# A change to a kernel

A Trainium2 kernel in raw Bass. Each change is traced through the code before it is run; then its result is given, and at the end why.

## The inputs

From the reference program:

~~~python
D_MODEL = 1024
BATCH = 1
SEQ = 256
DEPTH = 1
DEC_BATCH = 8
DEC_SEQ = 4
PAST_LEN = 1024
PAGE_SIZE = 128
M_HEADS = 4
M_DH = D_MODEL // 8
M_WIDTH = M_HEADS * M_DH
M_CHUNK = 64
A_HEADS = 8
A_KV = 2
A_HPG = A_HEADS // A_KV
A_DH = 64
A_WIDTH = A_HEADS * A_DH
CMP_STRIDE = 16
CMP_LEN = 2 * CMP_STRIDE
SEL_LEN = 64
N_SEL = 16
WINDOW = 512
Q_BLOCK = 128
SEL_Q_BLOCK = 64
ROPE_THETA = 500000.0
ROT_DIM = A_DH // 4
ATT_SCALE = A_DH ** -0.5
N_EXPERTS = 32
TOP_K = 4
D_EXPERT = D_MODEL
SWIGLU_LIMIT = 7.0
SWIGLU_ALPHA = 1.702
MOE_BLOCK = 128
EPS = 1e-6
IN_SIZES = (M_WIDTH, M_WIDTH, M_WIDTH, M_WIDTH, M_HEADS, M_HEADS, A_WIDTH, 6 * A_KV * A_DH, 3 * A_HEADS, D_MODEL, D_MODEL)
N_IN = 4 * M_WIDTH + 2 * M_HEADS + A_WIDTH + 6 * A_KV * A_DH + 3 * A_HEADS + 2 * D_MODEL
F_GATE_OFF = 4 * M_WIDTH + M_HEADS
kernel_name = 'hybrid_mlstm_nsa_moe_adaln_step'
~~~

The reference program's inputs, by name, type and shape:

~~~text
x_prompt: float32 [1, 256, 1024]
x_sample: float32 [8, 4, 1024]
cache_nsa_kv: float32 [1, 80, 128, 4, 2, 64]
state_win_kv: float32 [1, 8, 512, 2, 2, 64]
state_mlstm_C: float32 [1, 8, 4, 128, 128]
state_mlstm_n: float32 [1, 8, 4, 128]
state_mlstm_m: float32 [1, 8, 4]
page_table: int32 [8, 8]
c_prompt: float32 [1, 1024]
c_sample: float32 [8, 1024]
w_ada: float32 [1, 1024, 6144]
b_ada: float32 [1, 6144]
g_mix: float32 [1, 1024]
g_ffn: float32 [1, 1024]
w_in: float32 [1, 1024, 5408]
b_in: float32 [1, 5408]
q_norm_g: float32 [1, 64]
k_norm_g: float32 [1, 3, 64]
cmp_pe_k: float32 [1, 32, 64]
cmp_pe_v: float32 [1, 32, 64]
cmp_w_k: float32 [1, 32, 64, 64]
cmp_w_v: float32 [1, 32, 64, 64]
w_up_m: float32 [1, 512, 1024]
w_up_a: float32 [1, 512, 1024]
w_out: float32 [1, 1024, 1024]
w_router: float32 [1, 1024, 32]
b_router: float32 [1, 32]
w_gu: float32 [1, 32, 1024, 2048]
b_gu: float32 [1, 32, 2048]
w_dn: float32 [1, 32, 1024, 1024]
b_dn: float32 [1, 32, 1024]
~~~

## The kernel

This version passes the check below. Parts that the changes do not touch are left out, as marked.

~~~python
import numpy as np
import concourse.bass as bass
from concourse import mybir
from contextlib import ExitStack
F32 = mybir.dt.float32
BF16 = mybir.dt.bfloat16
I32 = mybir.dt.int32
U32 = mybir.dt.uint32
ALU = mybir.AluOpType
ACT = mybir.ActivationFunctionType
AX = mybir.AxisListType
P = 128
D = 1024
SEQ = 256
DB, DT = 8, 4
NTOK = SEQ + DB * DT
TILES = [(0, 128), (128, 128), (256, 32)]
PAST = 1024
PAGE = 128
MH, MD = 4, 128
# ... lines 21 to 25 left out
NEXP, TOPK = 32, 4
CAP = 64
OVER = (NTOK * TOPK + NEXP * (CAP - 1)) // CAP - NEXP
# ... lines 29 to 40 left out
def constants():
# ... lines 42 to 51 left out
    for b in range(DB):
        sel[1 + b, SEQ + b * DT:SEQ + (b + 1) * DT] = 1
    t["sel"] = sel
    pos = np.concatenate([np.arange(SEQ), PAST + np.tile(np.arange(DT), DB)]).astype(np.float32)
# ... lines 56 to 60 left out
    oh = np.zeros((P, MH * P))
    for h in range(MH):
        oh[h, h * P:(h + 1) * P] = 1
    t["head_row"] = oh
    r = np.arange(DB * DT)
    same = (r[:, None] // DT == r[None, :] // DT) & (r[:, None] <= r[None, :])
    m = np.full((P, DB * DT), NEG)
    m[:DB * DT] = np.where(same, 0.0, NEG)
    t["sample_t"] = m
    m = np.zeros((P, DB))
    m[r, r // DT] = 1
# ... lines 72 to 78 left out
    combo, j, tt = i // 32, (i % 32) // DT, i % DT
    used = i % 32 < HPG * DT
    g = (combo[:, None] == combo[None, :]) & (tt[:, None] == tt[None, :]) & used[:, None] & used[None, :]
    t["head_sum"] = g.astype(float)
    m = np.full((P, 4, DB * DT), 0.0)
    for rnd in range(4):
        b = 2 * rnd + combo // 2
        ok = (r[None, :] // DT == b[:, None]) & (r[None, :] % DT <= tt[:, None])
# ... lines 87 to 98 left out
    t["slot"] = np.tile(np.concatenate([np.arange(1, CAP + 1)] * 2), (P, 1))
# ... lines 100 to 105 left out
    cols, at = {}, 0
# ... lines 107 to 112 left out
        self.eng, self.own, self.sem, self.count = eng, own, sem, {}
# ... lines 114 to 118 left out
def program(nc, a, outs):
    _, CC = constants()
    ncols = max(e for _, e in CC.values())
    (y_prompt, y_sample, kv_prompt, kv_sample, win_prompt, win_sample,
     C_prompt, n_prompt, m_prompt, C_sample, n_sample, m_sample) = outs
    ctx = ExitStack()
    with ctx:
# ... lines 126 to 128 left out
        def sem(name):
            if name not in names:
                names[name] = ctx.enter_context(nc.semaphore(name))
            return names[name]
        mod_dram = nc.dram_tensor("mod_rows", [1 + DB * DT, 6 * D], F32).ap()
        gate_dram = nc.dram_tensor("branch_gates", [DB * DT, AH * 3], F32).ap()
        C = sb("const_tables", [P, ncols])
        x = sb("x_rows", [P, 3, D])
        ARENA = 47180
        arena = sb("arena", [P, ARENA])
# ... lines 139 to 141 left out
        at = [NW * WORDS]
        def take(*shape, dt=F32):
# ... lines 144 to 147 left out
            v = arena[:, at[0]:at[0] + words]
# ... lines 149 to 157 left out
        slots = [arena[:, n * WORDS:(n + 1) * WORDS] for n in range(NW + 2)]
# ... lines 159 to 209 left out
        def chunk_of(tag):
            kind, n = tag[0:2]
            if kind == "ada":
                rows = slice(tag[2] * 512, tag[2] * 512 + 512)
                return kt_(A["w_ada"][0][rows, n * D:(n + 1) * D])
# ... lines 215 to 224 left out
        chunk_at = {c[0]: n for n, c in enumerate(chunks)}
# ... lines 226 to 236 left out
        at[0] = AFTER_MQ
# ... lines 238 to 267 left out
        at[0] = HEADS
# ... lines 269 to 271 left out
        ptc = arena[:, qn.offset:qn.offset + 8 * P].rearrange("p (a b) -> p a b", a=8)
# ... lines 273 to 288 left out
        at[0] = oT.offset
# ... lines 290 to 295 left out
        assert at[0] <= w2.offset
        krow = arena[:, oT.offset:oT.offset + 768].rearrange("p (a b) -> p a b", a=2)
        at[0] = GATES
        crow = take(D)
        ctmp = take(D)
# ... lines 301 to 303 left out
        sqs = arena[:, mq.offset:mq.offset + D]
        gffn = arena[:, mq.offset + 4 * NTOK:mq.offset + 4 * NTOK + D]
        at[0] = ARENA - 16 * NTOK
        gT = take(16, NTOK)
        mod = arena[:, gT.offset:gT.offset + 4 * D]
        KEPT = ARENA - 16 * NTOK - 348
        assert HEADS_END <= KEPT, (HEADS_END, KEPT)
        at[0] = KEPT
# ... lines 312 to 318 left out
        at[0] = 0
# ... lines 320 to 333 left out
        at[0] = hT.offset
        wn_even = take(2, 4, 256)
        at[0] = BASE
# ... lines 337 to 360 left out
        def quarters(w):
            return [(c0, min(P, w - c0)) for c0 in range(0, w, P)]
        def cols_of(lo, n):
            return b_in[lo:lo + n * P].rearrange("(a p) -> a p", p=P)
        def bc(v, n):
            return v.partition_broadcast(n)
        NEAR = CC["eps"][1]
        first = [(crow[0:1, :], A["c_prompt"]), (crow[1:9, :], A["c_sample"]), (C[:, 0:NEAR], A["tables"][:, 0:NEAR])]
        rows_in = [(x[:, 0, :], A["x_prompt"][0][0:128]), (x[:, 1, :], A["x_prompt"][0][128:256]),
                   (x[0:32, 2, :], A["x_sample"].rearrange("b t d -> (b t) d"))]
        small = [(rows85[0:8, :], cols_of(0, 8)), (rows85[8:12, :], cols_of(1536, 4)),
                 (rows85[12:28, :], cols_of(3360, 16)),
                 (rows85[28:29, 0:64], A["k_norm_g"][0][0:1]), (rows85[28:29, 64:128], A["k_norm_g"][0][0:1]),
                 (rows85[29:45, :], A["cmp_pe_k"][0].rearrange("(a r) d -> a (r d)", r=2)),
                 (rows85[45:61, :], A["cmp_pe_v"][0].rearrange("(a r) d -> a (r d)", r=2)),
                 (rows85[61:69, :], A["g_mix"][0].rearrange("(a p) -> a p", p=P)),
                 (rows85[69:85, :], A["b_ada"][0][0:2 * D].rearrange("(a p) -> a p", p=P)),
                 (gffn[0:9, :], bc(A["g_ffn"][0], 9)),
                 (mod[0:9, :], bc(A["b_ada"][0][2 * D:], 9))]
        row_bias = [(rowbias[:, 0:512], bc(b_in[1024:1536], P)), (rowbias[:, 512:ZN], bc(b_in[2048:3360], P))]
        further = [(C[:, NEAR:], A["tables"][:, NEAR:])]
        for kind, name in enumerate(("cmp_w_k", "cmp_w_v")):
            src = A[name][0].rearrange("(h u r) d e -> r h d u e", h=2, r=2)
            for par in range(2):
                for half in range(2):
                    further.append((w2[par * DH:(par + 1) * DH, kind, :, half * DH:(half + 1) * DH], src[par, half]))
        L1_FIRST, L1_SMALL = len(first), len(small)
        def view_at(v_, *shape):
            o = v_.offset
            n = int(np.prod(shape))
            w_ = arena[:, o:o + n]
            return w_.rearrange("p (a b) -> p a b", a=shape[0]) if len(shape) == 2 else w_
        merged = gT[:, 0:8, :]
        at[0] = BASE
        squares = take(D)
        h2 = take(3, D)
        scale2 = take(2, D)
        shift2 = take(2, D)
# ... lines 399 to 404 stand in the diff
        assert at[0] <= BASE
        at[0] = 5 * WORDS
        bparts = take(3, D, dt=BF16)
        assert at[0] <= oT.offset
        mixed = arena[:, 38400 - 512:38400]
        assert h2T.offset + 8 * NTOK <= 38400 - 512
        ORDER = (2, 0, 1)
        at[0] = 38400
        wr = take(8, NEXP)
        brt = take(NEXP)
        ss2 = take(3)
        L = take(3, NEXP)
        EL = take(3, NEXP)
        m8 = take(3, 8)
        i8 = take(3, 8, dt=U32)
        i8f = take(3, 8)
        pick = take(4, NEXP)
        ssa = take(4)
        picked = take(3, NEXP)
        cnt = take(NEXP)
        ov = take(NEXP)
        ove = take(NEXP)
        ovs = take(NEXP)
        tmp32 = take(OVER * NEXP)
        tmp32b = take(OVER * NEXP)
        rnd64 = take(OVER)
        slot_of_tok = take(3, NBLK + 2)
        gate_of_tok = take(3, NBLK + 2)
        assert at[0] <= 41000, at[0]
        at[0] = 41000
        bias3 = take(3 * D, dt=BF16)
        assert at[0] <= gT.offset
        at[0] = gT.offset + 8 * NTOK
# ... lines 438 to 443 left out
        eslots = [arena[:, n * WORDS:(n + 1) * WORDS] for n in range(NE)]
        at[0] = NE * WORDS
        xr = take(512)
        xT = take(8, CAP)
# ... lines 448 to 450 left out
        assert at[0] <= h2.offset, at[0]
        at[0] = after_small
        actT = take(4, 2 * CAP)
        yb = take(512)
        oh = take(3, CAP)
        goh = take(3, 2 * CAP)
        GT = take(NTOK)
        bsel_gu = take(CAP, dt=BF16)
        bsel_dn = take(CAP, dt=BF16)
        assert at[0] <= ARENA, at[0]
        cb = arena[:, scale2.offset:scale2.offset + D].rearrange("p (a b) -> p a b", a=2)
        fin = arena[:, scale2.offset:scale2.offset + 3 * D].rearrange("p (a b) -> p a b", a=3)
        ROUNDS_OVER = -(-NTOK // CAP) - 1
        def ebank(k):
            return (bank_v + bank_s)[k]
        block = ctx.enter_context(nc.Block())
        def pe_late(pe, mm, tr, col_chunk, used):
# ... lines 468 to 487 left out
            def turn_rows(k, half):
# ... lines 489 to 492 left out
                for j in range(4):
                    last = tr(b[:, j * n:(j + 1) * n], h2[0:n, i, (4 * half + j) * P:(4 * half + j + 1) * P])
# ... lines 495 to 505 left out
                    filled("v", last)
            def place(k):
                i = ORDER[k]
                n = TILES[i][1]
                b = fill(pe, "v", ("place", i))
                for j in ORDER[:k]:
                    mm(b[0:n, 0:NEXP], K("ones", TILES[j][1], 0, n), picked[0:TILES[j][1], j, :], j == ORDER[0], False)
                pe.wait_ge(sem("picked_ready"), k + 1)
                filled("v", mm(b[0:n, 0:NEXP], K("upto", n, 0, n), picked[0:n, i, :], k == 0, True))
            for half in range(2):
                for i in (2, 0):
                    out_half(i, half)
            pe.wait_ge(sem("router_loaded"), 32)
            turn_rows(0, 0)
            turn_rows(0, 1)
            route(0, 0)
            route(0, 1)
            out_half(1, 0)
            turn_rows(1, 0)
            turn_rows(1, 1)
            out_half(1, 1)
            place(0)
            route(1, 0)
            route(1, 1)
            turn_rows(2, 0)
            turn_rows(2, 1)
            place(1)
            route(2, 0)
            route(2, 1)
            place(2)
            W = eslots
            def beside(bank, half):
# ... lines 538 to 546 stand in the diff
                    c = j // per * per * P + j % per
                    last = tr(ebank(bank)[:, j * P:(j + 1) * P], rows[:, c:c + (P - 1) * per + 1:per])
# ... lines 549 to 554 stand in the diff
                return last
            def pe_block(e):
                pe.wait_ge(sem("rows_turned"), e + 1)
                pe.wait_ge(sem("gu_bias_ready"), e + 1)
                pe.wait_ge(sem("gu_drained"), e + 1)
                for q in range(2):
                    for c in range(2):
                        b0 = q * D + c * 512
                        mm(beside(q, c), bsel_gu[0:96, :], bias3[0:96, b0:b0 + 512], True, False)
                for k in range(4):
                    pe.wait_ge(sem(f"expert_weights_{k}"), 16 * e + 16)
                    w = W[k].rearrange("p (t n) -> p t n", t=2)
                    for t in range(2):
                        for q in range(2):
                            for c in range(2):
                                last = mm(beside(q, c), xT[:, 2 * k + t, :], w[:, t, q * D + c * 512:q * D + (c + 1) * 512], False, k == 3 and t == 1)
                    last.then_inc(sem("gu_filled"), 1)
                pe.wait_ge(sem("rows_copied"), e + 1)
                gather(e + 2)
                pe.wait_ge(sem("act_ready"), e + 1)
                pe.wait_ge(sem("spread_turned"), e + 1)
                turn(6, ub, 4).then_inc(sem("act_turning"), 1)
                pe.wait_ge(sem("rows_copied"), e + 2)
                turn(7, xr, 2).then_inc(sem("rows_turning"), 1)
                pe.wait_ge(sem("y_drained"), e + 1)
                pe.wait_ge(sem("dn_bias_ready"), e + 1)
                for half in range(2):
                    b0 = 2 * D + half * 512
                    mm(beside(4, half), bsel_dn[0:96, :], bias3[0:96, b0:b0 + 512], True, False)
                pe.wait_ge(sem("act_turned"), e + 1)
                for c in range(2):
                    pe.wait_ge(sem(f"expert_weights_{4 + c}"), 16 * e + 16)
                    w = W[4 + c].rearrange("p (t n) -> p t n", t=4)
                    for j in range(4):
                        for half in range(2):
                            last = mm(beside(4, half), actT[:, j, c * CAP:(c + 1) * CAP], w[:, j, half * 512:half * 512 + 512],
                                      False, c == 1 and j == 3)
                        if j % 2 and 2 * c + j // 2 < 3:
                            i = 2 * c + j // 2
                            pe.wait_ge(sem("sum_drained"), 3 * e + i + 1)
# ... lines 595 to 599 left out
                for i, (o, n) in enumerate(TILES):
                    last = tr(ebank(6)[:, o:o + n], goh[0:n, i, :])
# ... lines 602 to 605 left out
            for i, (o, n) in enumerate(TILES):
# ... lines 607 to 612 left out
            for i in range(3):
                combine(2 * i, i).then_inc(sem("tail_filled"), 1)
# ... lines 615 to 654 left out
        def ve_late(ve, v, got, copy, tt, ts, stt, red, recip):
# ... lines 656 to 669 left out
            def residual(i, half):
                o, n = TILES[i]
                hs = slice(half * 512, half * 512 + 512)
                b = got(("mix", half, i))
                if i < 2:
                    tt(mixed[0:n, :], b[0:n, :], gate1[0:n, 0, hs], mul, VD)
                else:
                    for j in range(4):
                        c0 = half * 512 + j * P
                        tt(mixed[0:n, j * P:(j + 1) * P], b[32 * j:32 * j + n, 0:P], gate1[0:n, 1, c0:c0 + P], mul, VD if j == 3 else None)
                tt(x[0:n, i, hs], x[0:n, i, hs], mixed[0:n, :], add, "x_mixed")
                tt(h2[0:n, i, hs], x[0:n, i, hs], scale2[0:n, i // 2, hs], mul)
            def rows2(k):
                i = ORDER[k]
                n = TILES[i][1]
                ve.wait_ge(sem("rms"), 4 + k)
                recip(ss2[0:n, i:i + 1], ss2[0:n, i:i + 1])
                for half in range(2):
                    hs = slice(half * 512, (half + 1) * 512)
                    stt(h2[0:n, i, hs], h2[0:n, i, hs], ss2[0:n, i:i + 1], shift2[0:n, i // 2, hs], mul, add, "h2_rows")
            def choose(k):
                i = ORDER[k]
                n = TILES[i][1]
                b = got(("router", i))
                if k == 0:
                    ve.wait_ge(sem("router_loaded"), 32)
                l_ = L[0:n, i, :]
                tt(l_, b[0:n, 0:NEXP], brt[0:n, :], add, VD)
                v(ve.max(m8[0:n, i, :], l_))
                v(ve.max_index(i8[0:n, i, :], m8[0:n, i, :], l_))
                copy(i8f[0:n, i, :], i8[0:n, i, :])
                four = [n, TOPK, NEXP]
                tt(pick[0:n], K("expert", n).unsqueeze(1).to_broadcast(four), i8f[0:n, i, 0:TOPK].unsqueeze(2).to_broadcast(four), ALU.is_equal)
                red(picked[0:n, i, :], pick[0:n].rearrange("p k e -> p e k"), add, "picked_ready")
            T0 = slot_of_tok[:, :, 0:NEXP]
            def placed(k):
                i = ORDER[k]
# ... lines 707 to 712 stand in the diff
            residual(0, 0)
            bias_part(1)
# ... lines 715 to 720 stand in the diff
            residual(0, 1)
            choose(0)
            rows2(1)
            residual(1, 0)
            residual(1, 1)
            placed(0)
            rows2(2)
            choose(1)
            placed(1)
            choose(2)
            for i, (o, n) in enumerate(TILES):
                ts(ss2[0:n, i:i + 1], m8[0:n, i, 0:1], -1.0, mul, name="top_negated")
            placed(2)
            def spread_rows(e):
                return ve.tensor_tensor(oh, K("slot", P, 0, CAP).unsqueeze(1).to_broadcast([P, 3, CAP]),
                                        slot_of_tok[:, :, bass.ds(e, 1)].to_broadcast([P, 3, CAP]), ALU.is_equal)
            def gated_rows(e):
                for i in range(3):
                    last = ve.scalar_tensor_tensor(out=goh[:, i, :], in0=K("slot"), scalar=slot_of_tok[:, i, bass.ds(e, 1)],
                                                   in1=gate_of_tok[:, i, bass.ds(e, 1)].to_broadcast([P, 2 * CAP]),
                                                   op0=ALU.is_equal, op1=mul)
                return last
            v(spread_rows(0), "spread_ready")
            b = got("count")
            copy(cnt, b[:, 0:NEXP], VD)
            for name in ("gu_drained", "y_drained", "sum_drained"):
                ve.nop().then_inc(sem(name), 1)
            def select(dst, e):
                return ve.tensor_scalar(dst[0:96, :], ohx[0:96, bass.ds(e, 1)].to_broadcast([96, CAP]), 1.0, None, mul)
            v(select(bsel_gu, 0), "gu_bias_ready")
            v(select(bsel_dn, 0), "dn_bias_ready")
            ve.wait_ge(sem("gate_exp"), 3)
            G0 = gate_of_tok[:, :, 0:NEXP]
            for i, (o, n) in enumerate(TILES):
                tt(EL[0:n, i, :], EL[0:n, i, :], picked[0:n, i, :], mul)
            red(ssa[:, 0:3], EL, add)
            for i, (o, n) in enumerate(TILES):
# ... lines 758 to 762 left out
            def over_blocks():
                ts(ov, cnt, float(CAP), ALU.is_gt)
                for j in range(2, ROUNDS_OVER + 1):
                    ts(ovs, cnt, float(CAP * j), ALU.is_gt)
# ... lines 767 to 773 left out
                tt(o3(tmp32), o3(tmp32), o3(tmp32b), mul)
                copy(over_n[:, 0:1], ove[:, NEXP - 1:NEXP])
            def over_experts():
                tt(o3(tmp32b), o3(tmp32), K("expert").unsqueeze(1).to_broadcast(full), mul)
                red(bfi, o3(tmp32b), add)
                copy(over_e, bfi, "over_known")
                ts(ohx[0:96, NEXP:NBLK], bfi[0:96, :], K("expert_mod", 96), ALU.is_equal)
                tt(o3(tmp32b), o3(tmp32), ovs.unsqueeze(1).to_broadcast(full), mul)
                red(rnd64, o3(tmp32b), add)
                tt(rnd64, K("over_id"), rnd64, sub)
                ts(rnd64, rnd64, float(CAP), mul, float(CAP), add)
            def over_rows(i):
                tt(o3(tmp32b), o3(tmp32), slot_of_tok[:, i, 0:NEXP].unsqueeze(1).to_broadcast(full), mul)
                red(slot_of_tok[:, i, NEXP:NBLK], o3(tmp32b), add)
                tt(slot_of_tok[:, i, NEXP:NBLK], slot_of_tok[:, i, NEXP:NBLK], rnd64, sub)
                tt(o3(tmp32b), o3(tmp32), gate_of_tok[:, i, 0:NEXP].unsqueeze(1).to_broadcast(full), mul)
                red(gate_of_tok[:, i, NEXP:NBLK], o3(tmp32b), add)
            ve.wait_ge(sem("rows_filled"), 1)
            v(spread_rows(1), "spread_ready")
            def ve_block(e):
                ve.wait_ge(sem("gu_filled"), 4 * e + 4)
                ve.tensor_scalar(gbuf, ebank(0)[:, :], 7.0, None, mn).then_inc(sem("g_ready"), 1)
                ve.tensor_scalar(ub, ebank(1)[:, :], 7.0, -7.0, mn, mx).then_inc(sem("gu_drained"), 1)
                ve.wait_ge(sem("g_ready"), e + 1)
                ve.wait_ge(sem("gu_drained"), e + 2)
                ve.scalar_tensor_tensor(out=ub, in0=ub, scalar=1.0, in1=gbuf, op0=add, op1=mul).then_inc(sem("gu_product"), 1)
                ve.wait_ge(sem("gu_product"), e + 1)
                ve.wait_ge(sem("sigmoid_ready"), e + 1)
                ve.tensor_tensor(ub, ub, sgb, mul).then_inc(sem("act_ready"), 1)
                select(bsel_gu, e + 1).then_inc(sem("gu_bias_ready"), 1)
                ve.wait_ge(sem("rows_filled"), e + 2)
# ... lines 805 to 810 stand in the diff
                    ve.wait_ge(sem("sum_drained"), 3 * e + i + 2)
                    for half in range(2):
                        hs = slice(half * 512, half * 512 + 512)
                        ins = ve.tensor_tensor(x[0:n, i, hs], x[0:n, i, hs], cb[0:n, half, :], add)
                    ins.then_inc(sem("sum_added"), 1)
                    ve.wait_ge(sem("sum_added"), 3 * e + i + 1)
                ve.wait_ge(sem("dn_filled"), 2 * e + 1)
# ... lines 818 to 824 stand in the diff
            over_experts()
            for i in range(3):
                ve_block(2 + i)
# ... lines 828 to 842 stand in the diff
            def rms2(k):
                i = ORDER[k]
                n = TILES[i][1]
                if k < 2:
                    se.wait_ge(sem("x_mixed"), k + 3)
                    act(squares[0:n, :], x[0:n, i, :], ACT.Square, accum_out=ss2[0:n, i:i + 1])
                    act(ss2[0:n, i:i + 1], ss2[0:n, i:i + 1], ACT.Sqrt, "rms", bias=K("eps", n), scale=1.0 / D)
                    return
                se.wait_ge(sem("x_mixed"), 2 * k + 1)
                act(squares[0:n, 0:512], x[0:n, i, 0:512], ACT.Square, accum_out=ssa[0:n, 3:4])
                act(ssa[0:n, 3:4], ssa[0:n, 3:4], ACT.Identity, bias=K("eps", n), scale=1.0 / D)
                se.wait_ge(sem("x_mixed"), 2 * k + 2)
                act(squares[0:n, 512:], x[0:n, i, 512:], ACT.Square, accum_out=ss2[0:n, i:i + 1])
                act(ss2[0:n, i:i + 1], ss2[0:n, i:i + 1], ACT.Sqrt, "rms", bias=ssa[0:n, 3:4], scale=1.0 / D)
            def rows2_turned(k):
                i = ORDER[k]
                o, n = TILES[i]
                for half in range(2):
                    b = got(("h2T", i, half))
                    act(h2T[:, 4 * half:4 * half + 4, o:o + n], b[:, 0:4 * n].rearrange("p (j n) -> p j n", j=4), ACT.Copy, SD)
            rms2(0)
            rows2_turned(0)
            rms2(1)
            rows2_turned(1)
            rms2(2)
            rows2_turned(2)
            se.nop().then_inc(sem("spread_turned"), 1)
            def rows_copy(count):
                se.wait_ge(sem("rows_filled"), count)
                se.activation(xr[:, :], ebank(5)[:, :], ACT.Copy).then_inc(sem("rows_copied"), 1)
            def rows_turned(count):
                se.wait_ge(sem("rows_turning"), count)
                se.activation(xT.rearrange("p (h j) s -> p j h s", h=2), ebank(7).rearrange("p (j h s) -> p j h s", j=4, h=2),
# ... lines 876 to 878 left out
            for i, (o, n) in enumerate(TILES):
                se.wait_ge(sem("top_negated"), i + 1)
                act(EL[0:n, i, :], L[0:n, i, :], ACT.Exp, "gate_exp", bias=ss2[0:n, i:i + 1])
            def se_block(e):
                se.wait_ge(sem("g_ready"), e + 1)
                se.activation(sgb, gbuf, ACT.Sigmoid, scale=1.702).then_inc(sem("sigmoid_ready"), 1)
                rows_copy(e + 2)
                se.wait_ge(sem("act_turning"), e + 1)
                se.activation(actT.rearrange("p j s -> p (j s)"), ebank(6)[:, :], ACT.Copy).then_inc(sem("act_turned"), 1)
                rows_turned(e + 2)
                se.wait_ge(sem("dn_filled"), 2 * e + 2)
                se.activation(yb[:, :], ebank(4)[:, :], ACT.Copy).then_inc(sem("y_drained"), 1)
                se.wait_ge(sem("spread_turning"), e + 1)
                se.activation(GT[:, :], ebank(6)[:, 0:NTOK], ACT.Copy).then_inc(sem("spread_turned"), 1)
            blocks(se, se_block)
            barrier(se, "se")
            barrier(se, "se")
        def pool_late(pool, dma):
            def mod_rows(dst, part, name):
                dma(dst[0:DB * DT, 1, :], mod_dram[1:1 + DB * DT, part * D:(part + 1) * D], name)
                dma(dst[:, 0, :], bc(mod_dram[0, part * D:(part + 1) * D], P), name)
            mod_rows(gate1, 2, "gate1_rows")
            for i, (o, n) in enumerate(TILES):
                src = A["x_prompt"][0][o:o + n] if i < 2 else A["x_sample"].rearrange("b t d -> (b t) d")
                dma(x[0:n, i, :], src, "x_again")
            dma(brow[0:32, :], A["b_gu"][0][:, 0:D], "bias_loaded")
            dma(brow[32:64, :], A["b_gu"][0][:, D:2 * D], "bias_loaded")
            dma(brow[64:96, :], A["b_dn"][0], "bias_loaded")
            mod_rows(scale2, 4, "scale2_rows")
            mod_rows(shift2, 3, "scale2_rows")
            dma(wr, A["w_router"][0].rearrange("(t p) e -> p t e", p=P), "router_loaded")
            dma(brt, bc(A["b_router"][0], P), "router_loaded")
            pool.wait_ge(sem("bias_parts"), 1)
            for k in range(3):
# ... lines 913 to 928 stand in the diff
            def load_chunk(k, e):
                if k < 4:
                    src = wg[bass.ds(e, 1), k * 256:(k + 1) * 256, :]
                else:
                    src = wd[bass.ds(e, 1), (k - 4) * 512:(k - 3) * 512, :]
                sp.dma_start(eslots[k], src.rearrange("o (p t) n -> p (o t n)", p=P)).then_inc(sem(f"expert_weights_{k}"), 16)
            sp.wait_ge(sem("v_filled"), tags["v"].index(("up_a", 3)) + 1)
            load_chunk(0, 0)
            load_chunk(2, 0)
            ring, m = chunk_last[("up_a", 0)]
            sp.wait_ge(sem(f"{ring}_filled"), m)
            load_chunk(1, 0)
            sp.wait_ge(sem("bias_placed"), 16 * 9)
            load_chunk(5, 0)
            for k in range(3, 5):
                ring, m = chunk_last[("out", 1)]
                sp.wait_ge(sem(f"{ring}_filled"), m)
                load_chunk(k, 0)
            def reload(e1, expert):
                for k in range(6):
                    if k < 4:
                        sp.wait_ge(sem("gu_filled"), 4 * e1 - 3 + k)
                    else:
                        sp.wait_ge(sem("dn_filled"), 2 * e1 + (k - 5))
                    load_chunk(k, expert)
            with sp.Fori(1, NEXP) as e:
                reload(e, e)
            sp.wait_ge(sem("over_known"), 1)
            n = sp.value_load(over_n[0:1, 0:1], min_val=0, max_val=OVER)
            with sp.If(n > 0):
                with sp.Fori(0, n) as b:
# ... lines 960 to 975 stand in the diff
            def mm(out, l, r, first, last):
                return pe.matmul(out, l, r, start=first, stop=last)
            def tr(out, in_):
                n = in_.shape[0]
                return pe.transpose(out, in_, ident[0:n, 0:n])
            def used(tag, ring):
                chunk_last[tag] = (ring, len(tags[ring]))
            pe.wait_ge(sem("c_silu"), 1)
            pe.wait_ge(sem("first_loads"), 16 * L1_FIRST)
            b = fill(pe, "v", "cT")
            for t in range(8):
                last = tr(b[:, t * 9:t * 9 + 9], crow[0:9, t * P:(t + 1) * P])
            filled("v", last)
            for i, (o, n) in enumerate(TILES):
                pe.wait_ge(sem("x_normed"), i + 1)
                for half in range(2):
                    b = fill(pe, "s", ("hT", i, half))
                    for j in range(4):
                        last = tr(b[:, j * n:(j + 1) * n], x[0:n, i, (4 * half + j) * P:(4 * half + j + 1) * P])
                    filled("s", last)
            after(pe, "v", "cT")
            def ada_part(part):
                b = fill(pe, "v", ("ada", part))
                n = 32 if part < 2 else 9
                for half in range(2):
                    w = weights(pe, ("ada", part, half))
                    for t in range(4):
                        for j in range(4):
                            last = mm(b[32 * j:32 * j + n, 0:256], csil[:, 4 * half + t, 0:n], w[:, t, j * 256:(j + 1) * 256],
                                      (half, t) == (0, 0), (half, t) == (1, 3))
                    if half == 0:
# ... lines 1007 to 1029 left out
            def row_chunk(c):
                w_ = ROW_CHUNKS[c][1]
                w = weights(pe, ("row", c))
                for i, (o, n) in enumerate(TILES):
                    b = fill(pe, "v", ("row", c, i))
                    for t in range(8):
# ... lines 1036 to 1039 left out
                        else:
                            for j, (c0, cw) in enumerate(quarters(w_)):
                                last = mm(b[32 * j:32 * j + n, 0:cw], hT[:, t, o:o + n], w[:, t, c0:c0 + cw], t == 0, t == 7)
# ... lines 1043 to 1095 left out
            for name, c in (("gi", ZI), ("gf", ZF)):
                b = fill(pe, "v", name)
                for i, (o, n) in enumerate(TILES):
# ... lines 1099 to 1135 left out
            for i in range(2):
                for g in range(2):
                    b = fill(pe, "v", ("cs", i, g))
                    gp = slice(g * DH, (g + 1) * DH)
# ... lines 1140 to 1155 left out
            for i, (o, n) in enumerate(TILES):
# ... lines 1157 to 1166 left out
            for h in range(MH):
                q_, k_ = mq[:, h, :], mq[:, 4 + h, :]
                b = fill(pe, "v", ("krow", h))
                for i, (o, n) in enumerate(TILES):
# ... lines 1171 to 1190 left out
                v_ = [ze(i, n, ZV + h * MD, MD) for i, (o, n) in enumerate(TILES)]
# ... lines 1192 to 1201 left out
                for bb in range(DB):
# ... lines 1203 to 1227 left out
                for i, (o, n) in enumerate(TILES):
# ... lines 1229 to 1231 left out
            def scores(u):
# ... lines 1233 to 1236 left out
                gp = slice(g * DH, (g + 1) * DH)
# ... lines 1238 to 1322 left out
            def four(tag, width, lhs, rhs):
                b = fill(pe, "v", tag)
                for c in range(4):
                    b2, g = c // 2, c % 2
                    gp = slice(g * DH, (g + 1) * DH)
# ... lines 1328 to 1428 left out
        def store_state(eng, dma, h):
            eng.wait_ge(sem("new_state"), h + 1)
            dma(C_prompt[0][0, h], Cpr[:, h % 2, :], f"state_stored_{h % 2}")
            dma(C_sample[0][:, h].rearrange("b v k -> v b k"), C0h[:, h % 2, :].rearrange("p (b k) -> p b k", b=DB), f"state_stored_{h % 2}")
        @block.vector
        def _(ve):
            v = Steps(ve, "vector_step", sem)
            def copy(out, in_, name=None):
                v(ve.tensor_copy(out, in_), name)
            def tt(out, p, q, op, name=None):
                v(ve.tensor_tensor(out, p, q, op), name)
# ... lines 1440 to 1460 left out
            for i, (o, n) in enumerate(TILES):
# ... lines 1462 to 1464 left out
            def ada_part(part):
                b = got(("ada", part))
                for j in range(4):
                    cs = slice((part - 2) * D + j * 256, (part - 2) * D + (j + 1) * 256)
                    tt(mod[0:9, cs], b[32 * j:32 * j + 9, 0:256], mod[0:9, cs], add, VD if j == 3 else None)
            def row_chunk(c):
                _, w_, zc = ROW_CHUNKS[c]
                for i, (o, n) in enumerate(TILES):
                    b = got(("row", c, i))
                    if i < 2:
                        tt(zr[0:n, i, zc:zc + w_], b[0:n, 0:w_], rowbias[0:n, zc:zc + w_], add, VD)
                        continue
                    parts = quarters(w_)
                    for j, (c0, cw) in enumerate(parts):
                        tt(zr[0:n, i, zc + c0:zc + c0 + cw], b[32 * j:32 * j + n, 0:cw], rowbias[0:n, zc + c0:zc + c0 + cw], add,
# ... lines 1480 to 1496 left out
            for half in range(2):
                hs = slice(4 * half, 4 * half + 4)
                for t in (4 * half, 4 * half + 2):
                    ts(hT[:, t, 0:SEQ], hT[:, t, 0:SEQ], smod[:, 0, t, 0:1], mul, smod[:, 1, t, 0:1], add)
                hs_ = hT[:, hs, SEQ:NTOK].rearrange("p t (b d) -> p t b d", d=DT)
                tt(hs_, hs_, smod[:, 0, hs, 1:9].unsqueeze(3).to_broadcast([P, 4, DB, DT]), mul)
                tt(hs_, hs_, smod[:, 1, hs, 1:9].unsqueeze(3).to_broadcast([P, 4, DB, DT]), add, "h_even")
# ... lines 1504 to 1563 left out
            stt(mod[0:9, 2 * D:3 * D], mod[0:9, 2 * D:3 * D], 1.0, gffn[0:9, :], add, mul, "scale_modulated")
# ... lines 1565 to 1576 left out
            def smp(t_):
                return t_[0:4, 256:288].rearrange("p (b t) -> p b t", t=DT)
            copy(smp(gb)[:, :, 0:1], smp(gf)[:, :, 0:1])
            for t in range(1, DT):
# ... lines 1581 to 1585 left out
            for t in range(1, DT):
                tt(smp(gM)[:, :, t:t + 1], smp(gM)[:, :, t - 1:t], smp(ga_)[:, :, t:t + 1], mx)
            ML = smp(gM)[:, :, DT - 1:DT]
            tt(gnd[0:4, :], gb[0:4, :], gM[0:4, :], add)
            copy(mfin[0:4, 0:1], gnd[0:4, 255:256])
            copy(mfin[0:4, 1:9].unsqueeze(2), smp(gnd)[:, :, DT - 1:DT], "m_final")
            r4 = lambda t_: t_[0:4, :].rearrange("p (b t) -> p b t", t=DT)
            tt(r4(gws), smp(ga_), ML.to_broadcast([4, DB, DT]), sub)
            tt(r4(gwi), m0b.to_broadcast([4, DB, DT]), smp(gM), sub)
# ... lines 1595 to 1655 left out
            for i, (o, n) in enumerate(TILES):
# ... lines 1657 to 1663 left out
            for h in range(MH):
# ... lines 1665 to 1677 left out
                for i, (nc_, dc, n) in enumerate(((0, 128, P), (129, 257, P), (258, 386, 32))):
# ... lines 1679 to 1694 left out
                hs = hrw[0:32, hb, 256:384]
                stt(hs, b[0:32, 0:128], wiT[0:32, h:h + 1], hs, mul, add, VD)
# ... lines 1697 to 1701 left out
                ts(hs, hs, d_, mul)
# ... lines 1703 to 1706 left out
                tt(vwb[0:32, hb, :].rearrange("p (b k) -> p b k", b=DB),
                   ze(2, 32, ZV + h * MD, MD).unsqueeze(1).to_broadcast([32, DB, MD]),
                   wsb[0:32, hb, :].unsqueeze(2).to_broadcast([32, DB, MD]), mul, "state_ops")
# ... lines 1710 to 1770 left out
            def compress(r, kind):
                dst = (kc2, vc2)[kind]
                b = got(("cmp_s", r, kind))
                if kind == 0:
                    for b2 in range(2):
                        c0 = 256 + (2 * r + b2) * 4
                        for src, dq in ((qT, qTr), (qrT, qrTr)):
                            copy(dq[:, b2, 0:16].rearrange("p (j t) -> p j t", t=4), src[:, :, c0:c0 + 4])
                copy(y22[0:64, :], b[64:128, 0:2 * P])
                for g in range(2):
                    gb_ = slice(g * P, (g + 1) * P)
# ... lines 1782 to 1825 left out
            def spans(r):
# ... lines 1827 to 1835 left out
                for half in range(2):
                    for m in range(2):
                        cs = slice(m * 256, (m + 1) * 256)
# ... lines 1839 to 1879 left out
        def _(se):
# ... lines 1881 to 1889 left out
            for i, (o, n) in enumerate(TILES):
                act(sqs[0:n, :], x[0:n, i, :], ACT.Square, accum_out=ssum[0:n, i:i + 1])
                act(ssum[0:n, i:i + 1], ssum[0:n, i:i + 1], ACT.Sqrt, "rms", bias=K("eps", n), scale=1.0 / D)
            for i, (o, n) in enumerate(TILES):
# ... lines 1894 to 1947 left out
            for i, (o, n) in enumerate(TILES):
# ... lines 1949 to 1975 left out
            se.wait_ge(sem("mod_stored"), 32 * (1 + DT))
# ... lines 1977 to 2017 left out
            def selected(r):
                for half, hi in ((0, 512), (1, 1056)):
                    cs = slice(512 * half, hi)
# ... lines 2021 to 2075 left out
        def _(pool):
            def dma(out, in_, name, tiny=False):
                pool.dma_start(out, in_, allow_slow_non_contiguous=tiny).then_inc(sem(name), 16)
# ... lines 2079 to 2084 left out
            def window_rows(r):
                for b2 in range(2):
                    dma(wns[r % 2][:, b2, :, :], A["state_win_kv"][0][2 * r + b2].rearrange("(c p) a g d -> p c (a g d)", p=P),
                        f"win_rows_{r % 2}")
            def state_in(h):
                dma(C0h[:, h % 2, :].rearrange("p (b k) -> p b k", b=DB), A["state_mlstm_C"][0][:, h].rearrange("b v k -> v b k"), f"state_C_{h % 2}")
            def store_mod(part):
                src = mod[:, (part - 2) * D:part * D]
                dma(mod_dram[0:1, part * D:(part + 2) * D], src[0:1, :], "mod_stored")
                for t in range(DT):
                    dma(mod_dram[1:, part * D:(part + 2) * D].rearrange("(b t) n -> t b n", t=DT)[t], src[1:9, :], "mod_stored")
            for o_, i_ in rows_in:
                dma(o_, i_, "x_loaded")
            for o_, i_ in small:
                dma(o_, i_, "small_loads")
            pool.wait_ge(sem("h_even"), 2)
            for o_, i_ in further:
                dma(o_, i_, "further_loads")
            for m in range(3):
                dma(kg[:, m, :], bc(A["k_norm_g"][0][m], P), "norm_rows")
            dma(qg, bc(A["q_norm_g"][0], P), "norm_rows")
            dma(pgi[0:1, :], A["page_table"].rearrange("(a b) n -> a (b n)", a=1), "page_table_loaded")
            dma(m0T[0:4, :], A["state_mlstm_m"][0].rearrange("b h -> h b"), "state_small", True)
            dma(n0r[0:32, :], A["state_mlstm_n"][0].rearrange("b h k -> (b h) k"), "state_small")
            dma(n0s[0:8, :, :], A["state_mlstm_n"][0], "state_small")
            state_in(0)
            state_in(1)
            for i in range(2):
                pool.wait_ge(sem("kv_rows"), i + 1)
                dma(kv_prompt[0][0, i * P:(i + 1) * P].rearrange("t a g d -> t (a g d)"), zr[:, i, ZKV:ZKV + 512], "kv_stored")
                dma(win_prompt[0][0, i * P:(i + 1) * P].rearrange("t a g d -> t (a g d)"), zr[:, i, ZKV + 512:ZKV + 768], "kv_stored")
            pool.wait_ge(sem("kv_stored"), 64)
            dma(pair, kv_prompt[0][0].rearrange("(p r) a g d -> p (r a g d)", r=2), "pair_rows")
# ... lines 2118 to 2121 left out
            dma(win_sample[0][:, 0:WIN - DT], A["state_win_kv"][0][:, DT:WIN], "window_moved")
# ... lines 2123 to 2143 left out
            pool_late(pool, dma)
        @block.sync
        def _(sp):
# ... lines 2147 to 2169 left out
            ws_ = win_sample[0][:, WIN - DT:WIN].rearrange("b t a g d -> b t (a g d)")
            for bb in range(DB):
                out_of(ws_[bb], zr[bb * DT:(bb + 1) * DT, 2, ZKV + 512:ZKV + 768], "sample_rows_stored")
            sp.wait_ge(sem("gates_stored"), 16)
            sp.wait_ge(sem("gates_cleared"), 1)
            for r in range(4):
                for c in range(4):
                    b_ = 2 * r + c // 2
                    g = c % 2
                    src = gate_dram[b_ * DT:(b_ + 1) * DT, g * HPG * 3:(g + 1) * HPG * 3].rearrange("t (j k) -> j t k", k=3)
# ... lines 2180 to 2195 left out
            sp.wait_ge(sem("sample_rows_stored"), 16 * (DB + 1))
# ... lines 2197 to 2204 left out
_OUTS = [((1, SEQ, D), "y_prompt"), ((DB, DT, D), "y_sample"),
         ((1, 1, SEQ, 4, KV, DH), "kv_prompt"), ((1, DB, DT, 4, KV, DH), "kv_sample"),
         ((1, 1, SEQ, 2, KV, DH), "win_prompt"), ((1, DB, WIN, 2, KV, DH), "win_sample"),
         ((1, 1, MH, MD, MD), "C_prompt"), ((1, 1, MH, MD), "n_prompt"), ((1, 1, MH), "m_prompt"),
         ((1, DB, MH, MD, MD), "C_sample"), ((1, DB, MH, MD), "n_sample"), ((1, DB, MH), "m_sample")]
# ... lines 2210 to 2221 left out
~~~

## The check

Each version is built for the chip and then run in the instruction-level simulator with its race detector on. The run must end, and the outputs must be finite and agree with the reference within bounds. A version can fail by a data race, a semaphore race, a deadlock, NaN or inf, wrong values, a read of memory that it has not written, or a refusal by the build. The simulator fills memory that was never written with NaN and refuses most reads of bytes that still belong to an earlier tile.

## Change 1, to the kernel above

~~~diff
--- before.py
+++ after.py
@@ -399,6 +399,8 @@
         h2T = take(8, NTOK)
         assert at[0] <= 38400
         gate2 = arena[:, h2T.offset:h2T.offset + 2 * D].rearrange("p (a b) -> p a b", a=2)
+        h2q, gate2q, xq = (arena[:, shift2.offset + D + n * 256:shift2.offset + D + (n + 1) * 256] for n in range(3))
+        SAMPLE_QUARTERS = [(32 * c, c // 2, (c % 2) * 256) for c in range(4)]
         brow = arena[:, h2T.offset:h2T.offset + D]
         at[0] = w2.offset
         gate1 = take(2, D)
@@ -538,9 +540,14 @@
                 return ebank(bank)[half * CAP:(half + 1) * CAP, :]
             def gather(count):
                 pe.wait_ge(sem("spread_ready"), count)
-                for i, (o, n) in enumerate(TILES):
+                for i in (0, 2, 1):
+                    n = TILES[i][1]
+                    if i == 2:
+                        for p0, half, c0 in SAMPLE_QUARTERS:
+                            mm(beside(5, half)[:, c0:c0 + 256], oh[p0:p0 + 32, 2, :], h2q[p0:p0 + 32, :], False, False)
+                        continue
                     for half in range(2):
-                        last = mm(beside(5, half), oh[0:n, i, :], h2[0:n, i, half * 512:(half + 1) * 512], i == 0, i == 2)
+                        last = mm(beside(5, half), oh[0:n, i, :], h2[0:n, i, half * 512:(half + 1) * 512], i == 0, i == 1)
                 last.then_inc(sem("rows_filled"), 1)
             def turn(bank, rows, per):
                 for j in range(4):
@@ -549,6 +556,11 @@
                 return last
             def combine(bank, i):
                 o, n = TILES[i]
+                if i == 2:
+                    for p0, half, c0 in SAMPLE_QUARTERS:
+                        hp = slice(half * CAP, (half + 1) * CAP)
+                        last = mm(ebank(bank)[p0:p0 + 32, 0:256], GT[hp, o:o + n], yb[hp, c0:c0 + 256], True, True)
+                    return last
                 for half in range(2):
                     hp = slice(half * CAP, (half + 1) * CAP)
                     last = mm(ebank(bank + half)[0:n, :], GT[hp, o:o + n], yb[hp, :], True, True)
@@ -707,6 +719,9 @@
                 n = TILES[i][1]
                 b = got(("place", i))
                 tt(T0[0:n, i, :], b[0:n, 0:NEXP], picked[0:n, i, :], mul, VD)
+                if i == 2:
+                    for p0, half, c0 in SAMPLE_QUARTERS[1:]:
+                        copy(T0[p0:p0 + 32, 2, :], T0[0:32, 2, :])
             ve.wait_ge(sem("bias_loaded"), 48)
             bias_part(0)
             residual(2, 0)
@@ -715,6 +730,9 @@
             residual(2, 1)
             bias_part(2)
             rows2(0)
+            for p0, half, c0 in SAMPLE_QUARTERS:
+                copy(h2q[p0:p0 + 32, :], h2[0:32, 2, half * 512 + c0:half * 512 + c0 + 256])
+                copy(xq[p0:p0 + 32, :], x[0:32, 2, half * 512 + c0:half * 512 + c0 + 256])
             for t_ in (yb, GT, ohx):
                 v(ve.memset(t_, 0.0))
             copy(ohx[0:96, 0:NEXP], K("expert_row", 96))
@@ -805,6 +823,12 @@
                 spread_rows(e + 2).then_inc(sem("spread_ready"), 1)
                 for i, (o, n) in enumerate(TILES):
                     ve.wait_ge(sem("sum_filled"), 3 * e + i + 1)
+                    if i == 2:
+                        ve.tensor_tensor(cb[:, 0, 0:256], ebank(2)[:, 0:256], gate2q, mul).then_inc(sem("sum_drained"), 1)
+                        ve.wait_ge(sem("sum_drained"), 3 * e + i + 2)
+                        ve.tensor_tensor(xq, xq, cb[:, 0, 0:256], add).then_inc(sem("sum_added"), 1)
+                        ve.wait_ge(sem("sum_added"), 3 * e + i + 1)
+                        continue
                     for half in range(2):
                         ins = ve.tensor_tensor(cb[0:n, half, :], ebank(2 + half)[0:n, :], gate2[0:n, i // 2, half * 512:half * 512 + 512], mul)
                     ins.then_inc(sem("sum_drained"), 1)
@@ -818,7 +842,7 @@
                 select(bsel_dn, e + 1).then_inc(sem("dn_bias_ready"), 1)
                 ve.wait_ge(sem("spread_turning"), e + 1)
                 gated_rows(e + 1).then_inc(sem("gated_ready"), 1)
-            ve.wait_ge(sem("gate2_rows"), 32)
+            ve.wait_ge(sem("gate2_rows"), 16 * 5)
             ve_block(0)
             over_blocks()
             ve_block(1)
@@ -828,15 +852,15 @@
                 over_rows(i)
             blocks(ve, ve_block, 5)
             barrier(ve, "ve")
-            for i, (o, n) in enumerate(TILES):
+            for i, (o, n) in enumerate(TILES[0:2]):
                 ve.wait_ge(sem("tail_filled"), i + 1)
                 for half in range(2):
                     hs = slice(half * 512, half * 512 + 512)
-                    tt(fin[0:n, i, hs], ebank(2 * i + half)[0:n, :], gate2[0:n, i // 2, hs], mul, "y_gated")
-                for half in range(2):
-                    if 2 * i + half > 2:
-                        hs = slice(half * 512, half * 512 + 512)
-                        tt(fin[0:n, i, hs], fin[0:n, i, hs], x[0:n, i, hs], add, "y_rows_late")
+                    tt(fin[0:n, i, hs], ebank(2 * i + half)[0:n, :], gate2[0:n, 0, hs], mul, "y_gated")
+            tt(fin[:, 1, 512:], fin[:, 1, 512:], x[:, 1, 512:], add, "y_rows_late")
+            ve.wait_ge(sem("tail_filled"), 3)
+            tt(fin[:, 2, 0:256], ebank(4)[:, 0:256], gate2q, mul)
+            tt(fin[:, 2, 0:256], fin[:, 2, 0:256], xq, add, "y_rows_late")
             barrier(ve, "ve")
         def se_late(se, act, got):
             SD = "s_drained"
@@ -913,16 +937,15 @@
                 for j in range(3):
                     dma(bias3[32 * k:32 * k + 32, j * D:(j + 1) * D], bparts[32 * j:32 * j + 32, k, :], "bias_placed")
             pool.wait_ge(sem("v_filled"), tags["v"].index(("router", 1)) + 1)
-            mod_rows(gate2, 5, "gate2_rows")
+            dma(gate2[:, 0, :], bc(mod_dram[0, 5 * D:6 * D], P), "gate2_rows")
+            for p0, half, c0 in SAMPLE_QUARTERS:
+                c = 5 * D + half * 512 + c0
+                dma(gate2q[p0:p0 + 32, :], mod_dram[1:1 + DB * DT, c:c + 256], "gate2_rows")
             barrier(pool, "pool")
-            for i, (o, n) in enumerate(TILES):
-                out = y_prompt[0][o:o + n, :] if i < 2 else y_sample.rearrange("b t d -> (b t) d")
-                for half in range(2):
-                    if 2 * i + half > 2:
-                        continue
-                    hs = slice(half * 512, half * 512 + 512)
-                    pool.wait_ge(sem("y_gated"), 2 * i + half + 1)
-                    pool.tensor_tensor(fin[0:n, i, hs], fin[0:n, i, hs], x[0:n, i, hs], ALU.add).then_inc(sem("y_rows"), 1)
+            for i, half in ((0, 0), (0, 1), (1, 0)):
+                hs = slice(half * 512, half * 512 + 512)
+                pool.wait_ge(sem("y_gated"), 2 * i + half + 1)
+                pool.tensor_tensor(fin[:, i, hs], fin[:, i, hs], x[:, i, hs], ALU.add).then_inc(sem("y_rows"), 1)
             barrier(pool, "pool")
         def sp_late(sp):
             wg, wd = A["w_gu"][0], A["w_dn"][0]
@@ -960,16 +983,19 @@
                     expert = sp.value_load(over_e[0:1, bass.ds(b, 1)], min_val=0, max_val=NEXP - 1)
                     reload(NEXP + b, expert)
             barrier(sp, "sp")
-            for i, (o, n) in enumerate(TILES):
-                out = y_prompt[0][o:o + n, :] if i < 2 else y_sample.rearrange("b t d -> (b t) d")
-                for half in range(2):
-                    hs = slice(half * 512, half * 512 + 512)
-                    if 2 * i + half > 2:
-                        sp.wait_ge(sem("y_rows_late"), 2 * i + half - 2)
-                    else:
-                        sp.wait_ge(sem("y_rows"), 2 * i + half + 1)
-                    sp.dma_start(out[:, hs], fin[0:n, i, hs]).then_inc(sem("output_stored"), 16)
-            sp.wait_ge(sem("output_stored"), 16 * 6)
+            for i, half in ((0, 0), (0, 1), (1, 0), (1, 1)):
+                o, n = TILES[i]
+                hs = slice(half * 512, half * 512 + 512)
+                if (i, half) == (1, 1):
+                    sp.wait_ge(sem("y_rows_late"), 1)
+                else:
+                    sp.wait_ge(sem("y_rows"), 2 * i + half + 1)
+                sp.dma_start(y_prompt[0][o:o + n, hs], fin[0:n, i, hs]).then_inc(sem("output_stored"), 16)
+            sp.wait_ge(sem("y_rows_late"), 2)
+            for p0, half, c0 in SAMPLE_QUARTERS:
+                c = half * 512 + c0
+                sp.dma_start(y_sample.rearrange("b t d -> (b t) d")[:, c:c + 256], fin[p0:p0 + 32, 2, 0:256]).then_inc(sem("output_stored"), 16)
+            sp.wait_ge(sem("output_stored"), 16 * 8)
             barrier(sp, "sp")
         @block.tensor
         def _(pe):
~~~

### Trace

1. The hunks, in order.
- Hunk 1: new views `h2q`, `gate2q`, `xq`, 256 words each, from `shift2.offset + D`; `SAMPLE_QUARTERS` = (0,0,0), (32,0,256), (64,1,0), (96,1,256).
- Hunk 2: `gather` runs tiles 0, 2, 1; tile 2 becomes four K=32 matmuls into bank `ebank(5)`.
- Hunk 3: `combine(bank, 2)` becomes four matmuls, K=64, M=32, into `ebank(bank)[p0:p0+32, 0:256]`.
- Hunk 4: `placed` copies `T0[0:32, 2, :]` to partitions 32, 64, 96.
- Hunk 5: copies of `h2` and `x` into `h2q` and `xq` after `rows2(0)`.
- Hunk 6: `ve_block` drains tile 2 from `ebank(2)[:, 0:256]` into `cb`, adds into `xq`.
- Hunk 7: `gate2_rows` wait 32 becomes 80.
- Hunk 8: tail on VectorE; `y_gated` gets 4 increments, `y_rows_late` 2.
- Hunk 9: five `gate2_rows` DMAs; three pool adds.
- Hunk 10: eight stores, `output_stored` wait 128.

2. Hunk 1: what do the views overlay? `shift2 = take(2, D)`, so words D..D+768 are `shift2[:, 1, 0:768]`, the sample shift. Its reader is `stt(..., shift2[0:n, i // 2, hs], ...)` in `rows2`, and `i // 2 == 1` only for tile 2, which is `rows2(0)`. `fin` spans `scale2.offset` plus 3D words, which ends at `shift2.offset + D`. `cb` is the first D words of `scale2`. Neither reaches the new views.

3. Hunk 5: can the copies overwrite the shift before it is read? They follow both `stt` of `rows2(0)` on VectorE and go through `copy`, which uses the stepper `v`. The body of `Steps` is left out. Sources are 32 partitions from partition 0, destinations 32 partitions at 0, 32, 64, 96, one input each. `x[0:32, 2, :]` is final after `residual(2, 1)`, which stands earlier. All 128 partitions of `h2q` and `xq` are written. TensorE reads `h2q` after `spread_ready`, which VectorE raises later than these copies.

4. Hunk 9: is the `gate2q` DMA ordered after the last read of `shift2[:, 1, 256:512]`? It is issued after `pool.wait_ge(sem("v_filled"), tags["v"].index(("router", 1)) + 1)`. Tile 1 is the last routed, and its rows come from `rows2(2)`, after `rows2(0)`. That wait closes it. Count: 1 + 4 DMAs give 80, equal to `16 * 5`. Only the full count is waited for.

5. Hunk 4: `spread_rows` compares all P partitions of `slot_of_tok`, so `oh[p0:p0+32, 2, :]` now repeats `oh[0:32, 2, :]`. `over_rows` works on all partitions and carries the copies into the overflow columns. `goh[:, 2, :]` is turned only from `[0:n]`, so the extra rows do not reach `GT`.

6. Hunk 2, flags. Tile 0, half 0 writes partitions 0:64 with `first` set; half 1 writes 64:128 with `first` set. Each clears its own two quadrants and sets bits on all 512 columns. The four sample matmuls and tile 1 then accumulate. The values would be right: quarter (32,0,256) adds `h2` columns 256:512 to columns 256:512 of half 0.

7. Hunk 2, the matmuls by tile position, for `gather(1)` and every later call:
- A: operands at partitions 0:32, output bank 5, partitions 0:64, columns 0:256.
- B: operands at 32:64, output bank 5, partitions 0:64, columns 256:512.
- C: operands at 64:96, output partitions 64:128, columns 0:256.
- D: operands at 96:128, output partitions 64:128, columns 256:512.
The row tile follows the operand start partition, so A and B are row tiles 0 and 32 of one tiling mode, K=32 and M=64. Both write quadrants 0 and 1 of bank 5. C and D are row tiles 64 and 96 and both write quadrants 2 and 3.

8. Is anything between A and B? The loop `for p0, half, c0 in SAMPLE_QUARTERS: mm(...)` has no `then_inc` and no `wait_ge`. The Trainium skill, "TensorE: Matmul & The Clock Gate", states that matmuls on distinct row groups start a few nanoseconds apart and run together. The Trainium skill, "PSUM — Partial Sum Buffer", states that different row tiles may not access one bank at once, that software must synchronise them, and that a different address in the same bank and quadrant still collides. Disjoint columns therefore do not separate A from B. The old loop started every operand at partition 0, one row tile. A with B, and C with D, are unordered writes to one bank and quadrant: a PSUM bank conflict.

9. Is the operand start at partition 96 refused? The tile position rule allows 0, 32, 64, 96, and the row comes from both operands, which start together (`oh[p0:...]`, `h2q[p0:...]`). The output starts at 0 or 64. No printed rule of the build is broken by these shapes; the builder's own checks are not printed.

10. Hunk 3: the four matmuls use row tiles 0, 0, 64, 64 (`hp`) and write quadrants 0, 1, 2, 3 of one bank. Each has its own quadrant, and each `first` clears only that quadrant. The measured collision needs the same bank and quadrant, but the vendor wording in step 8 goes by bank. The old code sent the two row tiles to `bank` and `bank + 1`; now rows 0 and 64 share a bank. This is a possible second conflict, first met in `pe_block(0)`, after the first gather.

11. Hunk 6, counts. For e=0, i=2: `sum_drained` starts at 1 from the `nop`, tiles 0 and 1 bring it to 3, this drain to 4, and the wait is `3*0+2+2 = 4`. `sum_added` reaches 3, wait 3. For e=5: 19 and 18, matching. The previous read of `cb` (tile 1) is closed by its `sum_added` wait. `ebank(2)[:, 0:256]` is fully written by the four quarters. Both SBUF inputs start at partition 0.

12. Hunks 8 to 10. `y_gated` counts 1 to 4; the pool waits 1, 2, 3. `y_rows` counts 3, and SP waits 1, 2, 3. `y_rows_late` is 1 after tile 1's second half and 2 after `fin[:, 2, 0:256]`. `combine(4, 2)` writes bank 4, which the tail reads after `tail_filled` 3. Stores: 4 + 4 = 8, so 128. Quarter columns 0, 256, 512, 768 cover `y_sample`. No wait lacks its increments.

13. Weighing. Counts, overlays and values close. The fault of step 8 exists on every schedule, since no semaphore lies between A and B, and it is met at the first `gather`, before `combine` runs. Step 10 ranks second, possible and later. A builder refusal of the tiled shapes cannot be shown from the printed lines. The forecast is a PSUM bank conflict in bank `ebank(5)` between row tiles, reported as a data race.

Verdict before the run: it fails with a data race (chance of passing: 27 in 100).

### Result

The version failed with a data race.

~~~text
PsumBankConflict: PSUM bank conflict (core 0): PE WRITE(bank_s1) and the earlier PE WRITE(bank_s1) both use PSUM bank 5, partitions 0-31, and nothing orders them: the earlier instruction is PE instruction #2155 and engine PE is only synchronized with PE instructions through #2152. PSUM collision: two Tensor Engine matmuls from different row tiles (stationary operands at SBUF partitions 0 and 32, tiling mode 32x64) write the same PSUM bank quadrant (partitions 0-63 and 0-63) without ordering. The PE array runs different row tiles of one tiling mode concurrently; on trn2 this is NRT error 1004 (PSUM_COLLISION) at 4 or more fp32 columns per matmul and silently wrong sums at 1-2 columns.
Prior Instruction I-2792 :  PE Matmult out=[dt.float32@bank_s1_set:[[512, 64], [1, 256]]] in=[dt.float32@arena_set+34528:[[47180, 32], [1, 256]], dt.float32@arena_set+46116:[[47180, 32], [1, 64]]] start_tensor_calc=False stop_tensor_calc=False tile_size=(32, 64) tile_position=(0, 0) 
Current Instruction I-2793 :  PE Matmult out=[dt.float32@bank_s1_set+256:[[512, 64], [1, 256]]] in=[dt.float32@arena_set+1544288:[[47180, 32], [1, 256]], dt.float32@arena_set+1555876:[[47180, 32], [1, 64]]] start_tensor_calc=False stop_tensor_calc=False tile_size=(32, 64) tile_position=(32, 0) 
~~~

## Trying a fix

Steps 7 and 8 found it: #2155 is quarter A, row tile 0, and the current matmul is B, row tile 32, both on bank 5, partitions 0-63. PE is synchronized only through #2152. C and D repeat this; one semaphore wait must separate both pairs.

~~~diff
--- before.py
+++ after.py
@@ -544,6 +544,10 @@
                     n = TILES[i][1]
                     if i == 2:
-                        for p0, half, c0 in SAMPLE_QUARTERS:
-                            mm(beside(5, half)[:, c0:c0 + 256], oh[p0:p0 + 32, 2, :], h2q[p0:p0 + 32, :], False, False)
+                        for par in range(2):
+                            for p0, half, c0 in SAMPLE_QUARTERS[par::2]:
+                                last = mm(beside(5, half)[:, c0:c0 + 256], oh[p0:p0 + 32, 2, :], h2q[p0:p0 + 32, :], False, False)
+                            if par == 0:
+                                last.then_inc(sem("sample_gathered"), 1)
+                                pe.wait_ge(sem("sample_gathered"), count)
                         continue
                     for half in range(2):
~~~

A and C now run first, in different quadrants; C's completion, which follows A's, releases B and D. Each gather adds one increment, and `count` is likely the gather's number, as for `spread_ready`. The next increment is issued after this wait. The remaining risks are the extra semaphore and a fault hidden later, chiefly in `combine`, whose row tiles share a bank but no quadrant. A pass is the likelier outcome. Chance of passing: 77 in 100.

The patched version passed the check.

The pass confirms that the semaphore between the two pairs closes the conflict, though the patched version was not run on a chip. It cures the fault and gives up only the overlap of A and C with B and D; B waits for C as well, though their quadrants differ. The four quarters stay. That `count` is the gather's number was a guess at the left-out first call.

## Why change 1 failed

The rule stands in the Trainium skill, "PSUM — Partial Sum Buffer": different row tiles of one tiling mode must not write one bank and quadrant unordered. Before the change, every operand in `gather` started at partition 0, so one row tile wrote the bank. By the message, a chip would report NRT error 1004, since each of these matmuls writes 256 columns. In `combine`, and in the patched `gather` with A beside C and B beside D, row tiles share a bank in separate quadrants; the vendor wording goes by bank, so that stays open in both.

The trace in hindsight. Steps 7 and 8 decided it, and they hold. The result settles step 9: the build accepted the operands at partition 96. The possible second conflict of step 10 remains in the patched version, and the checker does not object to it; that says nothing about the chip. The first run reported no conflict of C and D, since it stopped earlier. Step 3 rested on the left-out body of `Steps`, step 4 on left-out lines of `route`, and step 5 on left-out lines of `over_blocks`, which build the `tmp32` that `over_rows` reads.

To carry over. When a change spreads matmul operands over different start partitions, list for each matmul its row tile, output bank and output quadrants. Two row tiles of one tiling mode that meet in one bank and quadrant must be ordered, as by a semaphore wait between them, even on disjoint columns.
